# A change to a kernel

A Trainium2 kernel in raw Bass. Each change is traced through the code before it is run; then its result is given, and at the end why.

## The inputs

From the reference program:

~~~python
D_MODEL = 1024
BATCH = 1
SEQ = 256
DEPTH = 2
CHUNK = 64
MEM_LEN = 256
Q_BLOCK = 128
RMS_EPS = 1e-6
NEG_INF = -1e30
FOX_HEAD_DIM = 64
FOX_HEADS = (D_MODEL // 2) // FOX_HEAD_DIM
DIFF_QK_DIM = 64
DIFF_V_DIM = 2 * DIFF_QK_DIM
DIFF_HEADS = (D_MODEL // 2) // DIFF_V_DIM
ATTN_IN_WIDTH = 3 * FOX_HEADS * FOX_HEAD_DIM + FOX_HEADS + DIFF_HEADS * (4 * DIFF_QK_DIM + DIFF_V_DIM)
MLSTM_HEADS = 4
MLSTM_V_DIM = D_MODEL // MLSTM_HEADS
MLSTM_QK_DIM = MLSTM_V_DIM // 2
MLSTM_CONV = 4
MLSTM_IN_WIDTH = 2 * MLSTM_HEADS * MLSTM_QK_DIM + 2 * MLSTM_HEADS * MLSTM_V_DIM + 2 * MLSTM_HEADS
XATTN_HEADS = 4
XATTN_HEAD_DIM = D_MODEL // XATTN_HEADS
D_FF = 256 * math.ceil(8 * D_MODEL / 3 / 256)
FFN_CONV = 3
N_EVEN = (DEPTH + 1) // 2
N_ODD = DEPTH // 2
GRID_W = 64
CTX_LEN = 256
ROPE_BASE = 10000.0
EPS = 1e-6
MLA_HEADS = 8
MLA_NOPE = 64
MLA_ROPE = 32
MLA_QK = MLA_NOPE + MLA_ROPE
MLA_V = 64
MLA_Q_RANK = 384
MLA_KV_RANK = 256
GQA_HEADS = 8
GQA_KV_HEADS = 2
def setup_inputs(seed=0):
    out = dict(first_inputs(seed))
    for name, value in second_inputs(seed + 1).items():
        if name != "x":
            out[name + "_2"] = value
    return out
def setup_inputs(seed=0):
    import zlib
    import numpy as np
    out = dict(_drawn_inputs(seed))
    spreads = {}
    factors = {'mix_norm': 2.738,
     'xattn_norm': 8.0,
     'mem_norm': 8.0,
     'ffn_norm': 3.289,
     'diff_lk1': 8.0,
     'diff_lq2': 8.0,
     'diff_subln': 5.982,
     'mlstm_b_i': 64.0,
     'mlstm_head_norm': 8.0,
     'ffn_conv_b': 3.367,
     'final_norm': 2.994,
     'ctx_2': 3.317,
     'b_mod_2': 4.074,
     'g_norm1_2': 8.0,
     'g_norm2_2': 6.572,
     'g_cq_2': 8.0,
     'g_ckv_2': 8.0,
     'g_qn_mla_2': 8.0,
     'g_kn_mla_2': 8.0,
     'g_qn_gqa_2': 8.0,
     'g_kn_gqa_2': 8.0,
     'conv_b_2': 8.0}
    for name, (base, spread) in spreads.items():
        noise = np.random.default_rng([zlib.crc32(name.encode()), seed]).standard_normal(out[name].shape)
        drawn = base * np.exp(spread * noise) if base else spread * noise
        out[name] = __import__('jax').numpy.asarray(drawn.astype(out[name].dtype))
    for name, factor in factors.items():
        out[name] = (out[name] * factor).astype(out[name].dtype)
    return out
~~~

## The kernel

This version passes the check below. Parts that the changes do not touch are left out, as marked.

~~~python
from contextlib import ExitStack
import numpy as np
import concourse.bass as bass
from concourse import mybir
F32 = mybir.dt.float32
ALU = mybir.AluOpType
ACT = mybir.ActivationFunctionType
AX_X = mybir.AxisListType.X
P = 128
D = 1024
DK = D // P
T = 256
# ... lines 13 to 18 left out
RING = 4
# ... lines 20 to 23 left out
def wide_tiles(name, k_tiles, col, row=0):
    return [(name, row + k * P, col + n * P, P, P) for k in range(k_tiles) for n in range(4)]
def cut(tiles, size=4 * DK):
# ... lines 27 to 74 left out
def ffn_stages(s, up, down):
    tiles = []
# ... lines 77 to 84 left out
        for tiles in slabs:
# ... lines 86 to 135 left out
SUBLN_SCALE = 1.0 / (1.0 - LAMBDA_INIT) ** 2
# ... lines 137 to 143 left out
    def tick(self, sem, *label):
        self.value[sem] = self.value.get(sem, 0) + 1
        assert label not in self.found, label
        self.found[label] = (sem, self.value[sem], 0)
        if self.open is not None:
            self.open.append(label)
        return self.handles[sem], 1
# ... lines 151 to 155 left out
    def of(self, *label, turn=0, back=0):
        if self.known is None:
            return self.handles["tensor_done"], 1
        sem, value, per_turn = self.known[label]
        return self.handles[sem], value + (turn - back) * per_turn if per_turn else value
# ... lines 161 to 166 left out
        self.before = dict(self.c.value)
# ... lines 168 to 180 left out
def two_blocks(nc, x_in, mem_in, ctx_in, c_in, small_in, weights_in, mod_in, out, known):
    table, _ = slab_table()
    cols, n_small = small_columns()
    first_slab = {}
    for g, (stage, _, _) in enumerate(table):
        first_slab.setdefault(stage, g)
    with ExitStack() as ctx:
        def sb(name, shape):
            return ctx.enter_context(nc.sbuf_tensor(name, shape, F32))
# ... lines 190 to 195 left out
        tick, of = C.tick, C.of
        TD, SD, VD, GD = "tensor_done", "scalar_done", "vector_done", "gpsimd_done"
        CD, MD = "conv_done", "mod_done"
        slots = [sb(f"slot{i}", [P, SLOT_TILES * P]) for i in range(2)]
        X = sb("X", [P, DK, 2 * T])
        XN = sb("XN", [P, DK, 2 * T])
        SQ = sb("SQ", [P, DK, 2 * T])
        small = sb("small", [P, n_small])
        arena = sb("arena", [P, ARENA])
        PR = sb("probs", [P, RING, 512])
        PTR = sb("probs_t", [P, 2, 512])
        RT = sb("rms", [P, 2, 512])
        pair_min = sb("pair_min", [P, RING, 4])
        pair_sum = sb("pair_sum", [P, RING, 4])
# ... lines 210 to 215 stand in the diff
        GAIN = sb("modulated_gain", [P, 2, 2, DK, 2])
        PS = ctx.enter_context(nc.psum_tensor("PS", [P, 8, 512], F32))
        def area(at, *shape):
            n = int(np.prod(shape))
            v = arena[:, at:at + n]
            names = " ".join("abc"[:len(shape)])
            return v.rearrange(f"p ({names}) -> p {names}", **{"abc"[i]: shape[i] for i in range(1, len(shape))}) \
                if len(shape) > 1 else v
# ... lines 224 to 231 left out
        OG = area(12288, DK, T)
        H = area(0, FM, 512)
# ... lines 234 to 239 left out
        QN = area(0, 4, 512)
        QR = area(2048, 2, 512)
        KN = area(3072, 4, 512)
        KR = area(5120, 2, 512)
        KRAW = area(6144, 512)
        spare = [area(6656, 3, 512), area(17920, 3, 512)]
        SQ_GQ = [PR[:, 0:2, :], spare[1][:, 0:2, :]]
# ... lines 247 to 251 left out
        QG = area(10240, 4, 512)
        KG = area(12288, 512)
        VG = area(12800, 4, P)
        FR = area(13312, 4, 512)
        OM = area(15360, 4, 512)
        OQ = area(17408, 4, 512)
        OF = SQ[:, 0:4, :]
        CQ = area(15360, 3, 512)
        CKV = area(16896, 2, 512)
        AB = spare[0][:, 0:2, :].rearrange("p r (l e) -> p r l e", l=2)
        Y = area(0, 8, 512)
        GT = PR
# ... lines 264 to 266 left out
        def col(name, i=0, lo=0, hi=P):
            a, n = cols[name]
            assert i < n
            return small[lo:hi, a + i:a + i + 1]
        def eps_col(kind, lo=0, hi=P):
            return col("eps", EPS_OF[kind], lo, hi)
        ident = sm("identity")
# ... lines 274 to 278 left out
        def claim(pe, bank):
            for label in lent.pop(bank, []):
                pe.wait_ge(*of(*label))
        def lend(bank, *labels):
            lent[bank] = list(labels)
# ... lines 284 to 308 left out
        def tensor_norm(pe, s, units, first=0, end=None):
            for u, un in list(enumerate(units))[first:end]:
# ... lines 311 to 317 left out
                for j in pieces:
                    chunks = chunks_of(j)
                    pe.wait_ge(*(of(s, "folded", u) if j == 0 and last > 1 else of(s, "sq", u, j)))
# ... lines 321 to 326 left out
        def scalar_square(act, s, units, u, j):
            src, sq, _ = units[u]["pieces"][j]
            for label in units[u]["ready"][j]:
                act.wait_ge(*of(*label))
            act.activation(sq, src, ACT.Square).then_inc(*tick(SD, s, "sq", u, j))
        def scalar_root(act, s, units, u):
# ... lines 333 to 336 left out
            act.activation(RT[0:un["parts"], u % 2, 0:un["n"]], un["pieces"][0][2][0], ACT.Sqrt)\
                .then_inc(*tick(SD, s, "rt", u))
        def scalar_shifts(act, s, units, u):
            for j, (o, _, _, shift, _) in enumerate(units[u]["outs"]):
                if shift is not None:
                    act.wait_ge(*of(s, "scaled", u, j))
                    act.activation(o, o, ACT.Identity, bias=shift).then_inc(*tick(SD, s, "out", u, j))
        def scalar_norm(act, s, units, after=()):
            for label in after:
                act.wait_ge(*of(*label))
            for u in range(len(units) + 1):
                if u < len(units):
                    if u >= units[u]["ring"]:
                        act.wait_ge(*of(s, "rstd", u - units[u]["ring"]))
# ... lines 351 to 373 left out
        def vector_norm(dve, s, units, outs=True):
# ... lines 375 to 390 left out
            dve.tensor_scalar(w, mean, un["scale"], EPS_VALUE[un["eps"]], ALU.mult, ALU.add)\
# ... lines 392 to 403 left out
        def norm_x(s, src, dst, gain, ready, segs, shift=None, scale=1.0, span=None):
# ... lines 405 to 414 left out
        def tensor_linear(pe, s, jobs, j0=0):
# ... lines 416 to 450 left out
        def reads_linear(eng, sem, which, s, jobs, j0=0):
# ... lines 452 to 461 left out
                    op(eng).then_inc(*tick(sem, s, "read", j, r))
# ... lines 463 to 547 left out
        def w_of(s, what, i, turn, back=0):
# ... lines 549 to 756 left out
        def gpsimd_up_seven(pool, s, n, early=None):
# ... lines 758 to 769 left out
            def body(i, turn, m):
# ... lines 771 to 778 left out
                dst = H[:, m - 1, 0:n] if turn is None else H[:, bass.ds(m - 1, 1), 0:n]
# ... lines 780 to 947 left out
        def tensor_attention(pe, s, units, ready=(), midway=None):
# ... lines 949 to 965 left out
            def turn(u):
                un = units[u]
                bank = TBANK + u % 2
                claim(pe, bank)
                pe.wait_ge(*of(s, "probs", u))
                for a, b in un["blocks"]:
                    mm = pe.transpose(PS[:, bank, b:b + P], PR[:, u % RING, a:a + P], ident)
                mm.then_inc(*tick(TD, s, "turned", u))
                lend(bank, (s, "probs_t", u))
# ... lines 975 to 995 left out
        def scalar_attention(act, s, units, midway=None):
            def exps(u):
# ... lines 998 to 1009 left out
                for i, (c0, c1, _) in enumerate(un["rows"]):
                    op = act.activation(pr[:, c0:c1], src[:, c0:c1], ACT.Exp, bias=st_min[:, u % RING, i:i + 1],
                                        scale=-1.0, accum_out=st_sum[:, u % RING, i:i + 1])
# ... lines 1013 to 1028 left out
        def vector_attention(dve, s, units):
            def minima(u):
# ... lines 1031 to 1036 left out
                if un["kind"] == "mlstm":
                    if u >= RING:
                        dve.wait_ge(*of(s, "turned", u - RING))
# ... lines 1040 to 1044 left out
                if un["rows"][0][2] is not None:
                    if u >= RING:
                        dve.wait_ge(*of(s, "turned", u - RING))
# ... lines 1048 to 1057 left out
            def recip(u):
# ... lines 1059 to 1078 left out
                if un["kind"] == "minus_lambda":
                    dve.wait_ge(*of(s, "rec", u))
                    dve.tensor_scalar(rec, rec, tiny[:, 8:9], None, ALU.mult).then_inc(*tick(VD, s, "rec2", u))
            def copy_t(u):
                un = units[u]
                dve.wait_ge(*of(s, "turned", u))
# ... lines 1085 to 1104 left out
        def tensor_pairs(pe, s, units, ready, early=None, late=None):
# ... lines 1106 to 1116 left out
            def turn(u):
                un = units[u]
                for i in (1, 0):
                    claim(pe, 4 + i)
                    pe.wait_ge(*of(s, "probs", u, i))
                    for a, b in un["blocks"]:
                        mm = pe.transpose(PS[:, 4 + i, b:b + P], PR[:, 2 * (u % 2) + i, a:a + P], ident)
                    mm.then_inc(*tick(TD, s, "turned", u, i))
                    lend(4 + i, (s, "probs_t", u, i))
# ... lines 1126 to 1149 left out
        def scalar_pairs(act, s, units, early=()):
            def exps(u):
                un = units[u]
                act.wait_ge(*of(s, "min", u))
                if u >= 2:
                    act.wait_ge(*of(s, "turned", u - 2, 0))
                if u >= RING:
                    act.wait_ge(*of(s, "rec", u - RING))
                src = PS if un["rows"][0][2] is None else PR
                for i in range(2):
# ... lines 1160 to 1166 stand in the diff
                un = units[u]
                if un["out_last"]:
                    act.wait_ge(*of(s, "values", u))
                    act.activation(un["dst"], PS[:, 6 + un["out"] % 2, 0:T], ACT.Copy)\
                        .then_inc(*tick(SD, s, "out", un["out"]))
            def copy_t(u):
                act.wait_ge(*of(s, "turned", u, 1))
# ... lines 1174 to 1176 left out
                act.activation(PT[u % 2][:, 1, 0:n], PS[:, 5, 0:n], ACT.Copy).then_inc(*tick(SD, s, "probs_t", u, 1))
# ... lines 1178 to 1186 left out
        def vector_pairs(dve, s, units):
            def minima(u):
# ... lines 1189 to 1192 left out
                if units[u]["rows"][0][2] is not None:
                    if u >= 2:
                        dve.wait_ge(*of(s, "turned", u - 2, 0))
                    for i in range(2):
                        for j, (c0, c1, mask) in enumerate(units[u]["rows"]):
                            op = dve.tensor_tensor_reduce(
                                PR[:, 2 * (u % 2) + i, c0:c1], PS[:, 2 * (u % 2) + i, c0:c1], mask, 1.0, BIG, ALU.add,
                                ALU.min, pair_min[:, u % RING, i * n + j:i * n + j + 1])
                    op.then_inc(*tick(VD, s, "min", u))
                    return
# ... lines 1203 to 1209 stand in the diff
                if u >= RING:
                    for i in range(2):
                        dve.wait_ge(*of(s, "probs", u - RING, i))
                dve.reciprocal(pair_rec[:, u % RING, 0:n], pair_sum[:, u % RING, 0:n]).then_inc(*tick(VD, s, "rec", u))
                dve.wait_ge(*of(s, "rec", u))
                if units[u].get("minus_lambda"):
                    second = pair_rec[:, u % RING, n // 2:n]
                    dve.tensor_scalar(second, second, tiny[:, 8:9], None, ALU.mult).then_inc(*tick(VD, s, "rec2", u))
# ... lines 1218 to 1224 left out
            def copy_t(u):
                dve.wait_ge(*of(s, "turned", u, 0))
# ... lines 1227 to 1246 left out
        def feature_jobs(rhs, ready, n_tiles, reads, k_tiles=DK, segs=(0,), bank0=0, width=P, j0=0):
# ... lines 1248 to 1250 left out
            for j in range(n_tiles // per):
                bank = (bank0 + j) % 4
                groups = [(PS[0:width, bank, i * n:(i + 1) * n], [(width, rhs(k), ready(k)) for k in range(k_tiles)])
# ... lines 1254 to 1256 left out
        def copy_op(dst, src):
            return lambda e: e.tensor_copy(dst, src)
        def act_op(dst, src, func=ACT.Copy, **kw):
            return lambda e: e.activation(dst, src, func, **kw)
        def copies(_, bank):
            return PS[:, bank, :].rearrange("p (i t) -> p i t", i=2)
        def tensor_tokens(pe, s, lhs, token_tiles, k_tiles, halves, bank0, cols_n=512, ready=None, between=None, ring=4):
# ... lines 1264 to 1286 left out
        def reads_tokens(act, s, dsts, bank0, cols_n=512, ring=4):
            for j, dst in enumerate(dsts):
# ... lines 1289 to 1292 left out
                act.activation(dst, src, ACT.Copy).then_inc(*tick(SD, s, "tokread", j))
# ... lines 1294 to 1297 left out
        def add_norm(s, units, after=()):
            add(tensor=lambda pe: tensor_norm(pe, s, units), scalar=lambda a: scalar_norm(a, s, units, after),
                vector=lambda d: vector_norm(d, s, units), gpsimd=lambda p: gpsimd_norm(p, s, units))
        def add_linear(s, jobs, j0=0):
# ... lines 1302 to 1304 left out
        def memory_keys(q):
            groups = [(PS[:, 5, i * T:(i + 1) * T],
# ... lines 1307 to 1325 left out
        def add_tokens(s, lhs, token_tiles, k_tiles, halves, bank0, dsts, cols_n=512, ready=None, ring=4):
            add(tensor=lambda pe: tensor_tokens(pe, s, lhs, token_tiles, k_tiles, halves, bank0, cols_n, ready, ring=ring),
                scalar=lambda a: reads_tokens(a, s, dsts, bank0, cols_n, ring))
        def add_attention(s, units, ready=(), midway=(None, None)):
# ... lines 1330 to 1333 left out
        def add_pairs(s, units, ready=(), early=(None, ()), late=None):
# ... lines 1335 to 1337 left out
        def add_ffn(s, block, segs, norm, gate=None, aside=None, halves=None):
            n = T * len(segs)
            early = block == "b"
# ... lines 1341 to 1365 left out
        def add_out(s, rhs, ready, k_tiles, segs, gate=None, needs=None, then=None, mod=None):
            def reads(j, bank):
# ... lines 1368 to 1404 left out
        def add_out_halves(s, rhs, ready, k_tiles, last, gate, norms, x_at, part=seg, seven=None):
# ... lines 1406 to 1408 left out
            bank_of = lambda m: {6: 3, 7: 1}[m] if seven else m % 4
# ... lines 1410 to 1494 left out
        def half_norms(s, gain, before, shift=None):
# ... lines 1496 to 1576 left out
        def lstm_units():
            units = []
            for h in range(4):
# ... lines 1580 to 1589 left out
                bias = [tiny[:, 16 + 4 * i + h:17 + 4 * i + h] for i in range(2)]
# ... lines 1591 to 1598 left out
        def vector_start(dve):
            dve.wait_ge(sems["loaded_rest"], 16)
            dve.memset(tiny[:, 63:64], 0.0).then_inc(sems[CD], PAIRS)
            C.value[CD] = PAIRS
            dve.memset(tiny[:, 62:63], 0.0).then_inc(sems[MD], 1)
            C.value[MD] = 1
# ... lines 1605 to 1614 stand in the diff
            dve.wait_ge(*of("lambda", "difference"))
            dve.tensor_scalar(tiny[:, 8:9], tiny[:, 4:5], -LAMBDA_INIT, None, ALU.add)\
                .then_inc(*tick(VD, "lambda", "ready"))
        def tensor_start(pe):
# ... lines 1619 to 1623 left out
        def scalar_start(act):
            act.wait_ge(sems["loaded_rest"], 16)
            act.wait_ge(*of("lambda", "sums"))
            act.activation(tiny[:, 2:4], PS[:, 5, 0:2], ACT.Exp).then_inc(*tick(SD, "lambda", "exps"))
# ... lines 1628 to 1630 left out
        for l in range(2):
            mixnorm = norm_x(f"mixnorm{l}", X, XN, lambda m, g, l=l: col(f"mix_norm{l}", m), prev_ready, [0])
            if l == 0:
# ... lines 1634 to 1642 left out
                def vector_mem_gain(dve):
                    dve.wait_ge(sems["loaded_mem"], 16)
                    for m in range(DK):
                        dve.tensor_scalar(MEMG[:, m, :], MEM[:, m, :], col("mem_norm0", m), None, ALU.mult)\
                            .then_inc(*tick(VD, "memnorm", "gain", m))
                def vector_mem_rstd(dve):
                    dve.wait_ge(*of("memnorm", "rstd", 0))
# ... lines 1650 to 1678 left out
            if l == 0:
                fw = sm("fox_w").rearrange("p (k h) -> p k h", k=DK)
                gates = dict(bank=4, groups=[(PS[0:8, 4, 0:T], [(fw[:, k, :], xn(k), ready(k)) for k in range(DK)])],
                             reads=[("vector", lambda e: e.tensor_scalar(rows[0:8, 3, :], PS[0:8, 4, 0:T],
# ... lines 1683 to 1703 left out
                un = [dict(pieces=[(O1[:, 4 + h, :], SQ[:, h, 0:T], [SQ[:, h, 0:T]])], parts=P, ones=ones, n=T,
                           scale=SUBLN_SCALE / P, eps="subln", ring=4, spare=OG[:, h, :], ready=[[("fox", "out", 4 + h)]],
# ... lines 1706 to 1715 left out
            else:
# ... lines 1717 to 1768 left out
                def lstm_reads(j, bank):
                    out_ = []
                    for i in range(2):
                        m = 2 * j + i
                        dst = SQ[:, m, 0:T]
                        out_.append(("scalar", act_op(dst, PS[:, bank, i * T:(i + 1) * T], ACT.Copy,
                                                      scale=tap(m, 3))))
# ... lines 1776 to 1795 left out
                def scalar_silu(act):
                    for m in range(0, 8, 2):
                        act.wait_ge(*of("lstmconv", 0, m + 1))
                        dst = (Q1 if m < 4 else K1)[:, m % 4:m % 4 + 2, :]
# ... lines 1800 to 1823 left out
                un = [dict(pieces=[(O1[:, 2 * h:2 * h + 2, :], SQ[:, 2 * h:2 * h + 2, 0:T],
                                    [SQ[:, 2 * h, 0:T], SQ[:, 2 * h + 1, 0:T]])], parts=P, ones=ones, n=T,
                           scale=1.0 / 256, eps="plain", ring=4, spare=Q1[:, 4 + h, :],
# ... lines 1827 to 1842 left out
                def gpsimd_headnorm(pool, un=un):
                    for h in range(4):
                        pool.wait_ge(*of("headnorm", "rstd", h))
# ... lines 1846 to 1889 left out
        for l in range(2):
# ... lines 1891 to 1911 left out
            order = (1, 0) if l == 0 else (0, 1)
            norm_of = ["bnorm0", "bnorm_ctx"] if l == 0 else ["bnorm1x", "bnorm1c"]
            def tensor_kv(pe, s=s, jobs=jobs, order=order, norm_of=norm_of, inside=l == 0):
                w = next_tiles(pe, 4 * DK)
                for g in order:
                    for j in range(4):
# ... lines 1918 to 1933 left out
                        if g == order[1]:
                            lend(j, *[(s, "read", j, r) for r in range(len(jobs[j]["reads"]))])
            add(tensor=tensor_kv, scalar=lambda a, s=s, jobs=jobs: reads_linear(a, SD, "scalar", s, jobs),
                vector=lambda d, s=s, jobs=jobs: reads_linear(d, VD, "vector", s, jobs))
            add_tokens(s, lambda k, t: XN[:, k, t * P:(t + 1) * P], 4, DK, 1, 0,
# ... lines 1939 to 1947 stand in the diff
            else:
                jobs = []
                for j in range(6):
                    tiles = [[0, 1], [2], [3, 4], [5, 6], [7, 8], [9, 10]][j]
                    bank = j % 4
                    groups = [(PS[:, bank, i * T:(i + 1) * T], [(P, xq(k), None) for k in range(DK)])
                              for i in range(len(tiles))]
                    t0, n = tiles[0], len(tiles)
# ... lines 1956 to 1970 stand in the diff
                pe.wait_ge(*of(*ready))
                pe.matmul(PS[:, bank, 0:T], rot, ap[:, 0:T], start=True, stop=True).then_inc(*tick(TD, ro, "rot", name))
                lend(bank, (ro, "sin", name))
            def gpsimd_cos(pool, name, ap, cs, ro=ro):
                pool.wait_ge(*of(ro, "rot", name))
                pool.tensor_tensor(ap[:, 0:T], ap[:, 0:T], cs, ALU.mult).then_inc(*tick(GD, ro, "cos", name))
            def vector_sin(dve, name, tmp, sn, bank, before=None, ro=ro):
                if before:
                    dve.wait_ge(*of(ro, "done", before))
                dve.wait_ge(*of(ro, "rot", name))
                dve.tensor_tensor(tmp, PS[:, bank, 0:T], sn, ALU.mult).then_inc(*tick(VD, ro, "sin", name))
            def gpsimd_done(pool, name, ap, tmp, ro=ro):
                pool.wait_ge(*of(ro, "sin", name))
# ... lines 1984 to 1988 left out
            add_norm_aside(f"kvnorm{l}", [dict(
                pieces=[(CKV, SQ[:, 0:2, :], [SQ[:, 0, :], SQ[:, 1, :]])], parts=P, ones=ones, n=512,
                scale=1.0 / 256, eps="plain", ring=2, ready=[[(f"kv{l}", "read", 1, 0)]],
# ... lines 1992 to 1994 left out
            add(gpsimd=lambda p, cos=gpsimd_cos, done=gpsimd_done, m=rope_m, t=kr_tmp: (cos(p, "KRAW", KRAW, m[1]),
                                                                                        done(p, "KRAW", KRAW, t)),
                vector=lambda d, sin=vector_sin, m=rope_m, t=kr_tmp: sin(d, "KRAW", t, m[2], 5))
            add_norm_aside(f"qnorm{l}", [dict(
                pieces=[(CQ[:, :, 0:nq], SQ[:, 2:5, 0:nq], [SQ[:, i, 0:nq] for i in (2, 3, 4)])], parts=P,
                ones=ones, n=nq, scale=1.0 / 384, eps="plain", ring=2, ready=[[q_read(0), q_read(1), q_read(2)]],
# ... lines 2001 to 2013 stand in the diff
                pe.wait_ge(*of(f"kvnorm{l}", "out", 0, 0))
                pe.wait_ge(*of(f"kvnorm{l}", "out", 0, 1))
                for m in range(4):
                    claim(pe, m)
# ... lines 2018 to 2024 left out
                for h in range(6):
                    claim(pe, h % 4)
                    for k in range(3):
                        mm = pe.matmul(PS[:, h % 4, 0:nq], next_tiles(pe), CQ[:, k, 0:nq], start=k == 0, stop=k == 2)
                        if k < 2:
                            used(mm)
                    finish(mm, s, "q", h)
# ... lines 2032 to 2038 stand in the diff
                        act.activation(KN[:, m, :], PS[:, m, :], ACT.Copy).then_inc(*tick(SD, s, "kread", m))
                reads_tokens(act, s, [VA[:, t, :] for t in range(4)], 0)
                for m in range(4):
# ... lines 2042 to 2050 stand in the diff
                    op.then_inc(*tick(VD, hn, "unused_set"))
                for m in range(0, 4, 2):
# ... lines 2053 to 2060 stand in the diff
                return sm("pick_halves")[:, 6 - 2 * i:38 - 2 * i] if name == "halves" else \
                    sm("pick_quarters")[:, 4 - 4 * i:36 - 4 * i] if name == "quarters" else \
                    sm("pick_all")[:, 8 * i:8 * i + 32]
            stat_groups = [
                [(pick("all", 0), SQ_KR, 512, (f"kv{l}", "read", 2, 0))]
# ... lines 2066 to 2072 stand in the diff
                    stat_groups[g].insert(0, (pick("all", 1), SQ_KR, 512, (f"kv{l}", "read", 2, 0)))
            def tensor_stat(pe, hn=hn, stat_groups=stat_groups, nq=nq):
                claim(pe, STAT)
                if nq < 512:
                    pe.wait_ge(*of(hn, "unused_set"))
                for i in range(7):
                    for g, terms in enumerate(stat_groups):
                        if i < len(terms):
                            lhs, sq, n, label = terms[i]
# ... lines 2082 to 2084 left out
                mm.then_inc(*tick(TD, hn, "stat"))
                lend(STAT, (hn, "w"))
            def scalar_stat(act, hn=hn):
                act.wait_ge(*of(hn, "w"))
                act.activation(RST, WST, ACT.Sqrt).then_inc(*tick(SD, hn, "rt"))
            def vector_stat(dve, hn=hn):
                dve.wait_ge(*of(hn, "stat"))
                dve.tensor_scalar(WST, PS[:, STAT, :], sm("stat")[:, 0:1], sm("stat")[:, 1:2], ALU.mult, ALU.add)\
# ... lines 2093 to 2097 left out
                dve.tensor_tensor(WST, IST, RST, ALU.mult).then_inc(*tick(VD, hn, "t"))
                dve.wait_ge(*of(hn, "t"))
                dve.scalar_tensor_tensor(out=RST, in0=RST, scalar=-0.5, in1=WST, op0=ALU.mult, op1=ALU.mult)\
                    .then_inc(*tick(VD, hn, "rt*t"))
                dve.wait_ge(*of(hn, "rt*t"))
                dve.scalar_tensor_tensor(out=RST, in0=RST, scalar=1.5, in1=WST, op0=ALU.add, op1=ALU.mult)\
# ... lines 2104 to 2125 stand in the diff
                g, _, _, _, heads, _, _, _ = tiles[name, t]
                each = P // heads
                claim(pe, bank)
                pe.wait_ge(*of(hn, "rstd"))
                for i in range(heads):
                    mm = pe.matmul(PS[each * i:each * (i + 1), bank, 0:n], select(32 * g + heads * t + i, each), RST[:, 0:n],
                                   start=True, stop=True, skip_group_check=True)
                mm.then_inc(*tick(TD, hn, "spread", name, t))
                lend(bank, (hn, "out", name, t))
            def vector_out(dve, name, t, hn=hn, ro=ro, tiles=tiles, bank_of=bank_of):
                g, dst, src, n, _, _, gain, _ = tiles[name, t]
                if name == "KR" and t == 0:
                    dve.wait_ge(*of(ro, "done", "KRAW"))
                dve.wait_ge(*of(hn, "spread", name, t))
                dve.scalar_tensor_tensor(out=dst, in0=src, scalar=gain, in1=PS[:, bank_of["S", name, t], 0:n],
                                         op0=ALU.mult, op1=ALU.mult).then_inc(*tick(VD, hn, "out", name, t))
# ... lines 2142 to 2144 left out
            fu = [(g, g4) for g in segs for g4 in range(4)]
# ... lines 2146 to 2169 left out
            def scalar_four(act, u, s4=s4, fu=fu):
                if u < len(fu):
# ... lines 2172 to 2174 left out
                    act.activation(AB[:, u % 2, :, :], PS[:, 4 + u % 2, :].rearrange("p (l e) -> p l e", l=2),
                                   ACT.Copy).then_inc(*tick(SD, s4, "ab", u))
                if 1 <= u <= len(fu):
                    g, g4 = fu[u - 1]
# ... lines 2179 to 2213 stand in the diff
            def gpsimd_heads(pool, tiles=tiles, ropes=ropes, cos=gpsimd_cos, done=gpsimd_done):
                for r, name in enumerate(ropes):
                    cos(pool, name, tiles[name][1], tiles[name][7][1])
                    if r:
                        done(pool, ropes[r - 1], tiles[ropes[r - 1]][1], SIN[(r - 1) % 4])
                done(pool, ropes[-1], tiles[ropes[-1]][1], SIN[(len(ropes) - 1) % 4])
# ... lines 2220 to 2230 left out
            for fam in range(2):
                for t in range(4):
# ... lines 2233 to 2240 left out
                    for g in segs:
                        dst = (OM if fam == 0 else OQ)[:, t, seg[g]]
                        if g == 0:
                            for qt in range(2):
                                sc = score_terms(parts, qt * P, 0, 512, 0)
# ... lines 2246 to 2251 stand in the diff
                            sc = [x for j, (c0, c1) in enumerate(FULL)
                                  for x in score_terms(parts, T + j * P, T, 2 * T, c0)]
# ... lines 2254 to 2259 stand in the diff
                          (f"kv{l}", "tokread", 3)]
            def tensor_four_last(pe, fu=fu, four=tensor_four):
                four(pe, len(fu) - 1)
                four(pe, len(fu))
            scalar_four_last = [lambda a, u=len(fu) - 1 + i, four=scalar_four: four(a, u) for i in range(2)]
            s = f"merge{l}"
            steps = [(t, b) for t in range(4) for b in range(3)]
# ... lines 2267 to 2348 left out
            def scalar_merge(act, s=s, l=l, nq=nq, hq=hq, n_units=len(units)):
                act.wait_ge(*of(f"batt{l}", "turned", n_units - 1, 0))
                def sigmoid(j, src):
                    if j >= 4:
                        act.wait_ge(*of(s, "sum" if steps[j // 2 - 2][1] else "gated", j - 4))
                    act.activation(GT[:, j % 4, 0:nq], src, ACT.Sigmoid).then_inc(*tick(SD, s, "sig", j))
# ... lines 2355 to 2357 left out
                for u in range(1, len(steps)):
                    if l == 0 and u == 2:
                        act.wait_ge(sems["loaded_c"], 16 * 3)
                        act.activation(LATEC, LATEC, ACT.Silu).then_inc(*tick(SD, "late_silu"))
# ... lines 2362 to 2364 left out
                    act.activation(P1C[:, 0:hq], PS[:, BA, 0:hq], ACT.Copy).then_inc(*tick(SD, s, "p1_copied", u))
# ... lines 2366 to 2369 left out
            def vector_merge(dve, s=s, l=l, nq=nq, hq=hq, fu=fu, n_units=len(units), slot_of=merge_slot,
# ... lines 2371 to 2374 left out
                dve.wait_ge(*of(f"four{l}", "b", len(fu) - 1))
# ... lines 2376 to 2381 left out
                for u, (t, b) in enumerate(steps):
# ... lines 2383 to 2415 left out
                    for i in range(2):
# ... lines 2417 to 2419 left out
                        dst = Y[:, 2 * t + i, 0:nq] if b == 0 else GT[:, j % 4, 0:nq]
# ... lines 2421 to 2631 left out
    for _, tiles, at in table:
# ... lines 2633 to 2657 left out
def small_array(inp):
# ... lines 2659 to 2697 left out
    halves, quarters, every = np.zeros((P, 6 + 32)), np.zeros((P, 4 + 32)), np.zeros((P, 40))
# ... lines 2699 to 2704 left out
    stat = np.ones((P, 2))
    for g, (scale, kind) in enumerate(((1 / MLA_QK, "plain"), (1.0, "q_mla"), (1.0, "q_gqa"), (1 / GQA, "plain"))):
# ... lines 2707 to 2742 left out
    for _ in range(2):
# ... lines 2744 to 2753 left out
~~~

## The check

Each version is built for the chip and then run in the instruction-level simulator with its race detector on. The run must end, and the outputs must be finite and agree with the reference within bounds. A version can fail by a data race, a semaphore race, a deadlock, NaN or inf, wrong values, a read of memory that it has not written, or a refusal by the build. The simulator fills memory that was never written with NaN and refuses most reads of bytes that still belong to an earlier tile. The race detector takes semaphore waits and drains, with what follows from them, as order. Queue order serves between TensorE's matmuls and transposes, except in the row-tile case below; on another engine it does not order a compute instruction's write after an earlier compute instruction's read, whatever the distance. It also counts as data races, when nothing orders them, two engines on one PSUM bank and 32-partition quadrant, reads included; two matmuls from different row tiles of one tiling mode into one bank and quadrant; and two Pool instructions in which different Q7 cores both read or both write the same 16 partitions, the cores being counted from each operand's start partition. A wait on an engine's compute instruction covers its earlier compute instructions. Most reads of SBUF or PSUM bytes last written under another tensor's name are refused, padding included.

## Change 1, to the kernel above

~~~diff
--- before.py
+++ after.py
@@ -210,6 +210,7 @@
         pair_rec = sb("pair_rec", [P, RING, 4])
         st_min, st_sum, st_rec = [t[:, :, 0:2] for t in (pair_min, pair_sum, pair_rec)]
         tiny = sb("tiny", [P, 64])
+        QRST = sb("query_rstd", [P, 4, 2, 8])
         rows = arena[0:8, 14336:14336 + 8 * T].rearrange("p (r t) -> p r t", r=8)
         row_of = lambda r: arena[:, 14336 + r * T:14336 + r * T + T]
         MOD = sb("modulation", [P, 2, 48, 2])
@@ -1160,7 +1161,8 @@
                     for j, (c0, c1, _) in enumerate(un["rows"]):
                         r = i * len(un["rows"]) + j
                         op = act.activation(PR[:, 2 * (u % 2) + i, c0:c1], src[:, 2 * (u % 2) + i, c0:c1], ACT.Exp,
-                                            bias=pair_min[:, u % RING, r:r + 1], scale=-1.0,
+                                            bias=pair_min[:, u % RING, r:r + 1],
+                                            scale=un["rstd"][:, j, i:i + 1] if "rstd" in un else -1.0,
                                             accum_out=pair_sum[:, u % RING, r:r + 1])
                 op.then_inc(*tick(SD, s, "exp", u))
             def output(u):
@@ -1203,7 +1205,12 @@
                 src = PS[:, 2 * (u % 2):2 * (u % 2) + 2, :]
                 if n == 2:
                     src = src.rearrange("p b (r k) -> p (b r) k", r=2)
-                dve.tensor_reduce(pair_min[:, u % RING, 0:2 * n], src, AX_X, ALU.min).then_inc(*tick(VD, s, "min", u))
+                top = pair_min[:, u % RING, 0:2 * n]
+                dve.tensor_reduce(top, src, AX_X, ALU.max).then_inc(*tick(VD, s, "max", u))
+                dve.wait_ge(*of(s, "max", u))
+                top = top.rearrange("p (i j) -> p i j", i=2)
+                dve.scalar_tensor_tensor(out=top, in0=top, scalar=-1.0, in1=units[u]["rstd"].rearrange("p j i -> p i j"),
+                                         op0=ALU.mult, op1=ALU.mult).then_inc(*tick(VD, s, "min", u))
             def recip(u):
                 n = 2 * len(units[u]["rows"])
                 dve.wait_ge(*of(s, "exp", u))
@@ -1605,10 +1612,6 @@
             a = cols["diff_l"][0]
             dve.tensor_tensor(tiny[:, 0:2], small[:, a:a + 2], small[:, a + 2:a + 4], ALU.mult)\
                 .then_inc(*tick(VD, "lambda", "products"))
-            for l in range(2):
-                for i, (n, j) in enumerate((("qn_mla", 0), ("qn_mla", 1), ("qn_gqa", 0))):
-                    dve.tensor_scalar(tiny[:, 40 + 3 * l + i:41 + 3 * l + i], col(f"g_{n}{l}", j), -1.0, None,
-                                      ALU.mult).then_inc(*tick(VD, "neg_gain", l, i))
             dve.wait_ge(*of("lambda", "exps"))
             dve.tensor_tensor(tiny[:, 4:5], tiny[:, 3:4], tiny[:, 2:3], ALU.subtract)\
                 .then_inc(*tick(VD, "lambda", "difference"))
@@ -1939,9 +1942,16 @@
                        [VG[:, t, :] for t in range(4)], cols_n=P)
             s = f"q{l}"
             qseg = [0, 1] if l == 0 else [0]
+            def query_reads(j, dst, sq, src, l):
+                def gained(dve):
+                    dve.wait_ge(*of(f"q{l}", "read", j, 0))
+                    return dve.tensor_scalar(dst, src, col(f"g_qn_gqa{l}", 0), None, ALU.mult)
+                return [("scalar", act_op(sq, src, ACT.Square)), ("vector", gained)]
             if l == 0:
-                def q_reads(j, bank):
-                    dst = CQ[:, j, :] if j < 3 else QG[:, j - 3, :] if j < 7 else FR[:, j - 7, :]
+                def q_reads(j, bank, l=l):
+                    if 3 <= j < 7:
+                        return query_reads(j, QG[:, j - 3, :], SQ_GQ[(j - 3) // 2][:, (j - 3) % 2, :], PS[:, bank, :], l)
+                    dst = CQ[:, j, :] if j < 3 else FR[:, j - 7, :]
                     return [("scalar", act_op(dst, PS[:, bank, :]))] if j % 2 else \
                         [("vector", copy_op(dst, PS[:, bank, :]))]
                 jobs = feature_jobs(xq, lambda k: None, 11, q_reads, segs=qseg)
@@ -1956,15 +1966,16 @@
                     dst = CQ[:, t0:t0 + n, 0:T] if t0 < 3 else QG[:, t0 - 3:t0 - 3 + n, 0:T] if t0 < 7 else \
                         FR[:, t0 - 7:t0 - 7 + n, 0:T]
                     src = PS[:, bank, 0:n * T].rearrange("p (i t) -> p i t", t=T)
-                    jobs.append(dict(bank=bank, groups=groups, reads=[
-                        ("scalar", act_op(dst, src)) if j % 2 else ("vector", copy_op(dst, src))]))
+                    jobs.append(dict(bank=bank, groups=groups, reads=query_reads(
+                        j, dst, SQ_GQ[(t0 - 3) // 2][:, :, 0:T], src, l) if 3 <= t0 < 7 else [
+                            ("scalar", act_op(dst, src)) if j % 2 else ("vector", copy_op(dst, src))]))
             q_read = lambda t, s=s, l=l: (s, "read", t if l == 0 else [0, 0, 1][t], 0)
             cq_jobs = 3 if l == 0 else 2
             hn, ro = f"hn{l}", f"rope{l}"
             rope_m = [sm("rot_mla")] + [sm("rope_mla")[:, i * T:(i + 1) * T] for i in range(2)]
             rope_g = [sm("rot_gqa")] + [sm("rope_gqa")[:, i * T:(i + 1) * T] for i in range(2)]
             kg, kn = col(f"g_kn_gqa{l}"), col(f"g_kn_mla{l}", 0)
-            qn, qr, qg = [tiny[:, 40 + 3 * l + i:41 + 3 * l + i] for i in range(3)]
+            qn, qr, qg = [col(f"g_{n}{l}", i) for n, i in (("qn_mla", 0), ("qn_mla", 1), ("qn_gqa", 0))]
             gqa_job = [3, 4, 5, 6] if l == 0 else [2, 2, 3, 3]
             def tensor_rot(pe, name, ap, rot, bank, ready, ro=ro):
                 claim(pe, bank)
@@ -2001,13 +2012,9 @@
                 outs=[(CQ[:, i, 0:nq], CQ[:, i, 0:nq], col(f"g_cq{l}", i), None, slice(0, nq))
                       for i in range(3)])], jobs[cq_jobs])
             add_linear(s, jobs[cq_jobs:], cq_jobs)
-            def scalar_squares_early(act, l=l, hn=hn, nq=nq, gqa_job=gqa_job):
+            def scalar_squares_early(act, l=l, hn=hn):
                 act.wait_ge(*of(f"kv{l}", "read", 3, 0))
                 act.activation(SQ_KG, KG, ACT.Square).then_inc(*tick(SD, hn, "sq", "KG"))
-                for i in range(2):
-                    act.wait_ge(*of(f"q{l}", "read", gqa_job[2 * i + 1], 0))
-                    act.activation(SQ_GQ[i][:, :, 0:nq], QG[:, 2 * i:2 * i + 2, 0:nq], ACT.Square)\
-                        .then_inc(*tick(SD, hn, "sq", "QG", i))
             add(scalar=scalar_squares_early)
             s = f"low{l}"
             def tensor_low(pe, s=s, l=l, nq=nq):
@@ -2032,7 +2039,7 @@
                     lend(h % 4, (s, "qread", h))
             q_dst = [QN[:, h, 0:nq] for h in range(4)] + [QR[:, h, 0:nq] for h in range(2)]
             q_sq = [a[:, 0:nq] for a in SQ_QN + SQ_QR]
-            def scalar_low(act, s=s, nq=nq, hn=hn, q_dst=q_dst, q_sq=q_sq):
+            def scalar_low(act, s=s, nq=nq, hn=hn, q_sq=q_sq):
                 for m in range(4):
                     if m % 2:
                         act.wait_ge(*of(s, "k", m))
@@ -2042,9 +2049,9 @@
                     act.wait_ge(*of(s, "kread", m))
                     act.activation(SQ_KN[m], KN[:, m, :], ACT.Square).then_inc(*tick(SD, hn, "sq", "KN", m))
                 for h in range(6):
-                    act.wait_ge(*of(s, "qread", h))
-                    act.activation(q_sq[h], q_dst[h], ACT.Square).then_inc(*tick(SD, hn, "sq", "Q", h))
-            def vector_low(dve, s=s, l=l, nq=nq, q_dst=q_dst, hn=hn):
+                    act.wait_ge(*of(s, "q", h))
+                    act.activation(q_sq[h], PS[:, h % 4, 0:nq], ACT.Square).then_inc(*tick(SD, hn, "sq", "Q", h))
+            def vector_low(dve, s=s, l=l, nq=nq, q_dst=q_dst, hn=hn, qn=qn, qr=qr):
                 if nq < 512:
                     for g in (1, 2):
                         op = dve.memset(PS[32 * g:32 * g + 32, 7, nq:512], 1.0)
@@ -2053,8 +2060,9 @@
                     dve.wait_ge(*of(s, "k", m))
                     dve.tensor_copy(KN[:, m, :], PS[:, m, :]).then_inc(*tick(VD, s, "kread", m))
                 for h in range(6):
-                    dve.wait_ge(*of(s, "q", h))
-                    dve.tensor_copy(q_dst[h], PS[:, h % 4, 0:nq]).then_inc(*tick(VD, s, "qread", h))
+                    dve.wait_ge(*of(hn, "sq", "Q", h))
+                    dve.tensor_scalar(q_dst[h], PS[:, h % 4, 0:nq], qn if h < 4 else qr, None, ALU.mult)\
+                        .then_inc(*tick(VD, s, "qread", h))
             add(tensor=tensor_low, scalar=scalar_low, vector=vector_low)
             STAT, RST, WST, IST = 7, RT[:, 1, :], PTR[:, 0, :], PTR[:, 1, :]
             def pick(name, i):
@@ -2066,7 +2074,7 @@
                 + [(pick("halves", i), SQ_KN[i], 512, (hn, "sq", "KN", i)) for i in range(4)],
                 [(pick("halves", i), SQ_QN[i][:, 0:nq], nq, (hn, "sq", "Q", i)) for i in range(4)]
                 + [(pick("quarters", i), SQ_QR[i][:, 0:nq], nq, (hn, "sq", "Q", 4 + i)) for i in range(2)],
-                [(pick("halves", i), SQ_GQ[i // 2][:, i % 2, 0:nq], nq, (hn, "sq", "QG", i // 2)) for i in range(4)],
+                [(pick("halves", i), SQ_GQ[i // 2][:, i % 2, 0:nq], nq, (f"q{l}", "read", gqa_job[i], 0)) for i in range(4)],
                 [(pick("halves", 0), SQ_KG, 512, (hn, "sq", "KG"))]]
             if nq < 512:
                 for g in (1, 2):
@@ -2104,22 +2112,35 @@
                     .then_inc(*tick(VD, hn, "rstd"))
             tiles = {("KG", 0): (3, KG, KG, 512, 2, 0, kg, rope_g)}
             for t in range(4):
-                tiles["QG", t] = (2, QG[:, t, 0:nq], QG[:, t, 0:nq], nq, 2, t, qg, rope_g)
-                tiles["QN", t] = (1, QN[:, t, 0:nq], QN[:, t, 0:nq], nq, 2, t, qn, None)
+                tiles["QG", t] = (2, QG[:, t, 0:nq], None, nq, 2, t, None, rope_g)
                 tiles["KN", t] = (0, KN[:, t, :], KN[:, t, :], 512, 2, t, kn, None)
             for t in range(2):
-                tiles["QR", t] = (1, QR[:, t, 0:nq], QR[:, t, 0:nq], nq, 4, t, qr, rope_m)
+                tiles["QR", t] = (1, QR[:, t, 0:nq], None, nq, 4, t, None, rope_m)
                 tiles["KR", t] = (0, KR[:, t, :], KRAW, 512, 4, t, 1.0, None)
-            order = [("S", "KG", 0), ("S", "QG", 0), ("S", "QR", 0), ("S", "KR", 0), ("four",),
-                     ("S", "QG", 1), ("S", "QR", 1), ("S", "KR", 1),
-                     ("R", "KG", 0), ("R", "QG", 0), ("R", "QR", 0), ("four",),
-                     ("S", "QG", 2), ("S", "KN", 0), ("S", "QN", 0), ("R", "QG", 1), ("R", "QR", 1), ("four",),
-                     ("S", "QG", 3), ("S", "KN", 1), ("S", "QN", 1), ("R", "QG", 2), ("four",),
-                     ("S", "KN", 2), ("S", "QN", 2), ("R", "QG", 3), ("four",), ("S", "KN", 3), ("S", "QN", 3)]
-            tasks = [o for o in order if o[0] != "four"]
-            bank_of = {o: u % 4 for u, o in enumerate(tasks)}
+            early = [("R", "QG", 0), ("R", "QG", 1), ("four",), ("R", "QG", 2), ("R", "QG", 3)]
+            middle = [("four",), ("R", "QR", 0), ("four",), ("R", "QR", 1), ("four",)]
+            order = [("S", "KG", 0), ("S", "KR", 0), ("S", "KR", 1), ("turn",), ("four",),
+                     ("S", "KN", 0), ("R", "KG", 0), ("S", "KN", 1), ("four",), ("S", "KN", 2), ("four",), ("S", "KN", 3)]
+            tasks = [o for o in early + middle + order if o[0] != "four"]
+            bank_of = {o: (u + 2) % 4 for u, o in enumerate(tasks)}
             ropes = [o[1:] for o in tasks if o[0] == "R"]
-            SIN = [SQ[:, 4 + i, 0:T] for i in range(4)]
+            SIN = [area(15360 + T * i, T) for i in range(4)]
+            raw_of = lambda name, t, l=l, gqa_job=gqa_job: (f"q{l}", "read", gqa_job[t], 1) if name == "QG" else \
+                (f"low{l}", "qread", 4 + t) if name == "QR" else (f"hn{l}", "out", "KG", 0)
+            def tensor_turn(pe, hn=hn, bank_of=bank_of, nq=nq):
+                bank = bank_of["turn",]
+                claim(pe, bank)
+                pe.wait_ge(*of(hn, "rstd"))
+                for i in range(nq // P):
+                    mm = pe.transpose(PS[:, bank, i * P:(i + 1) * P], RST[:, i * P:(i + 1) * P], ident)
+                mm.then_inc(*tick(TD, hn, "turn"))
+                lend(bank, (hn, "turned"))
+            def vector_turn(dve, hn=hn, bank_of=bank_of, nq=nq):
+                n = nq // P
+                src = PS[:, bank_of["turn",], 0:nq].rearrange("p (i g r) -> p i g r", g=4, r=32)
+                dve.wait_ge(*of(hn, "turn"))
+                dve.tensor_copy(QRST[:, 0:n], src[:, :, 1:3, 0:8]).then_inc(*tick(VD, hn, "turned"))
+                dve.wait_ge(*of(hn, "turned"))
             def tensor_spread(pe, name, t, hn=hn, tiles=tiles, bank_of=bank_of):
                 bank = bank_of["S", name, t]
                 n = tiles[name, t][3]
@@ -2179,35 +2200,40 @@
                     act.wait_ge(*of(s4, "b", u - 1))
                     act.activation(OF[:, g4, seg[g]], PS[:, 6 + (u - 1) % 2, 0:T], ACT.Copy)\
                         .then_inc(*tick(SD, s4, "out", u - 1))
-            lead = 4 if l == 0 else 3
-            def tensor_heads(pe, l=l, fu=fu, order=order, tiles=tiles, bank_of=bank_of, stat=tensor_stat, hn=hn,
-                             spread=tensor_spread, four=tensor_four, rot=tensor_rot, lead=lead):
-                four(pe, 0)
+            def tensor_heads(pe, fu=fu, early=early, middle=middle, order=order, tiles=tiles, bank_of=bank_of,
+                             stat=tensor_stat, spread=tensor_spread, four=tensor_four, rot=tensor_rot, turn=tensor_turn,
+                             raw_of=raw_of):
+                u = 0
+                def steps(part, u):
+                    for o in part:
+                        if o[0] == "S":
+                            spread(pe, *o[1:])
+                        elif o[0] == "turn":
+                            turn(pe)
+                        elif o[0] == "R":
+                            rot(pe, o[1:], tiles[o[1:]][1], tiles[o[1:]][7][0], bank_of[o], raw_of(*o[1:]))
+                        elif u < len(fu) - 1:
+                            four(pe, u)
+                            u += 1
+                    return u
+                u = steps(early, 0)
                 stat(pe)
-                for u in range(1, lead):
-                    four(pe, u)
-                u = lead
-                for o in order:
-                    if o[0] == "S":
-                        spread(pe, *o[1:])
-                    elif o[0] == "R":
-                        _, dst, _, _, _, _, _, rope = tiles[o[1:]]
-                        rot(pe, o[1:], dst, rope[0], bank_of[o], (hn, "out") + o[1:])
-                    elif u < len(fu) - 1:
-                        four(pe, u)
-                        u += 1
+                u = steps(order, steps(middle, u))
                 assert u == len(fu) - 1
             def scalar_heads(act, fu=fu, stat=scalar_stat, four=scalar_four):
                 four(act, 0)
                 stat(act)
                 for u in range(1, len(fu) - 1):
                     four(act, u)
-            def vector_heads(dve, tasks=tasks, tiles=tiles, bank_of=bank_of, ropes=ropes, stat=vector_stat,
-                             out=vector_out, sin=vector_sin):
-                stat(dve)
-                for o in tasks:
+            def vector_heads(dve, early=early, tasks=tasks, tiles=tiles, bank_of=bank_of, ropes=ropes, stat=vector_stat,
+                             out=vector_out, sin=vector_sin, turn=vector_turn):
+                for i, o in enumerate(tasks):
+                    if i == len(early) - 1:
+                        stat(dve)
                     if o[0] == "S":
                         out(dve, *o[1:])
+                    elif o[0] == "turn":
+                        turn(dve)
                     else:
                         r = ropes.index(o[1:])
                         sin(dve, o[1:], SIN[r % 4], tiles[o[1:]][7][2], bank_of[o], ropes[r - 4] if r >= 4 else None)
@@ -2246,6 +2272,7 @@
                                 vals = [(i, 64 * i, 64 * i + 64, qt * P, (qt + 1) * P, v(kt, i), kt * P, kt == 0, kt == 3)
                                         for kt in range(4) for i in range(2)]
                                 units.append(dict(scores=sc, rows=[(0, 512, None)],
+                                                  rstd=QRST[:, qt:qt + 1, fam, 2 * t:2 * t + 2],
                                                   blocks=[(b * P, b * P) for b in range(4)], values=vals, out=n_out,
                                                   out_first=qt == 0, out_last=qt == 1, dst=dst))
                         else:
@@ -2254,6 +2281,7 @@
                             vals = [(i, 64 * i, 64 * i + 64, 0, T, v(2 + kt, i), kt * T, kt == 0, kt == 1)
                                     for kt in range(2) for i in range(2)]
                             units.append(dict(scores=sc, rows=[(c0, c1, None) for c0, c1 in FULL], blocks=FULL_BLOCKS,
+                                              rstd=QRST[:, 2:4, fam, 2 * t:2 * t + 2],
                                               values=vals, out=n_out, out_first=True, out_last=True, dst=dst))
                         n_out += 1
             pair_ready = [(ro, "done", ropes[-1]), (hn, "out", *tasks[-1][1:]), (f"low{l}", "tokread", 3),
~~~

### Trace

1. Hunks in order.
- `QRST`: new SBUF tile [P,4,2,8], 256 bytes per partition.
- `exps`: the scale becomes `un["rstd"][:, j, i:i+1]`.
- `minima`: min becomes max, then a product with -1 and rstd; new tick `"max"`.
- `vector_start`: the negated gains in `tiny[:, 40:46]` go.
- `query_reads`: ACT squares and DVE gains QG straight from PSUM, reads 0 and 1.
- `qn, qr, qg`: now positive columns of `small`.
- `scalar_squares_early`: the QG squares go.
- `scalar_low`/`vector_low`: ACT squares from PSUM, DVE gains after it.
- `stat_groups`: the QG label changes.
- `tiles`, order lists, `bank_of`, `SIN` (now arena 15360..16383), and `tensor_turn`/`vector_turn`.
- heads: the new order.
- units: `rstd` slices of QRST.

2. Algebra. Before, negative gains gave negated scores, with min and scale -1. Now raw scores s, top = max(s), bias = -1·max·rstd, scale = rstd, so exp(rstd·(s - max)). rstd is positive and constant over a head, and rope is linear, so applying it after the scores is equal. The gain still precedes the rope.

3. Index layout. Exp uses r = i·rows + j and reads `rstd[:, j, i:i+1]`. The minima view `top` as `(i j)` with i=2 and rearrange rstd `p j i -> p i j`. For one row: shapes [P,2,1] both. For two rows: [P,2,2] both, and the reduce source `p (b r) k` gives the same order. For g=0, qt picks QRST row 0 or 1; for g=1, rows 2:4 match queries T + j·P. These agree.

4. Turn. RST has partitions 32g + head. A 128-column piece transposed gives columns 32g + r, viewed `(i g r)` with g=4, r=32. `src[:, :, 1:3, 0:8]` takes g=1 (MLA) and g=2 (GQA), eight heads each. `halves` puts QN tile t in rows 2t, 2t+1; `quarters` puts QR tile t in rows 4t..4t+3; both name the same heads. The unit's `fam, 2*t:2*t+2` matches. At l=1, nq=256: two transposes, `QRST[:, 0:2]`, and only units with qt 0,1. Could unused RST rows be NaN? The spread matmuls already contract over RST whole. Closed for NaN.

5. QRST ordering. DVE writes it, then waits on `(hn,"turned")`, so its later product reads landed data. ACT waits on `"min"`, a DVE increment after that write. At l=1 the copy waits on PE's turn, long after PE consumed l=0 probabilities that depended on ACT's exps. Ordered.

6. `"max"` then `"min"` in place: `dve.wait_ge(*of(s,"max",u))` closes the same-engine read after write. A unit without mask and without `rstd` would fail on the key; the printed unmasked units in the heads section all carry it, and masked ones return earlier. The other callers of `add_pairs` are left out.

7. query_reads. DVE's `gained` waits on read (j,0) of ACT, so the two never share the PSUM bank at once. l=0: jobs 3..6, shapes [P,512]. l=1: tiles [3,4] and [5,6] are jobs 2 and 3, shapes [P,2,T]; `gqa_job` is [2,2,3,3]. Does the bank's next claim cover read 1? `tensor_linear` is left out; the printed `tensor_kv` lends every read of `jobs[j]["reads"]`, and `lstm_reads` already returns two. Both reads exist in job order on each engine, ACT first, so no cycle appears.

8. Moved squares. SQ_GQ[1] is `spare[1][:, 0:2]`, arena 17920..18943. The removed block waited on `q read gqa_job[2i+1]`; at l=1 `gqa_job[1]` is 2, a DVE read, which covered DVE's earlier qnorm work. Now ACT writes this region at job 5 (l=0) or job 3 (l=1) after only PE's finish. If qnorm keeps scratch in `spare[1]`, its DVE or Pool readers may not be ordered. The `spare` of both aside norms and the body of `add_norm_aside` are left out, so this stays open and is the chief doubt. SQ_GQ[0] is in PR, whose earlier readers lie behind PE's chain.

9. low. ACT waits on `(s,"q",h)`, DVE on `(hn,"sq","Q",h)`, and PE's bank is lent `(s,"qread",h)`: PE h=4 waits on qread 0. No engine pair overlaps in one bank. Squares precede the gain, as the mean needs. The gain is a [P,1] column of `small`, loaded before `vector_start` proceeds.

10. Banks. tasks in order take 2,3,0,1 (QG), 2,3 (QR), then KG 0, KR 1,2, turn 3, KN0 0, R KG 1, KN 2,3,0. The last query banks of low are 0 and 1, and `claim` waits for each lender. The key `bank_of["turn",]` equals the task tuple.

11. Rope order. PE waits `raw_of`: QG read 1, QR qread 4+t, KG its out. Names match the ticks, including `("hn","out","KG",0)`. Pool's cos waits on rot, which carries the DVE write. SIN r=4 waits for done of rope 0; Pool issues done 0 after cos 1, whose rot precedes the stat, so no cycle. DVE runs four sins, then `stat` at index 4, then QR0; PE runs early, stat, middle. These line up.

12. SIN bytes 15360..16383 hold CQ slices 0 and 1. Is CQ still being read? PE's last query matmul precedes rot in PE order, and sin waits on rot; a wait on a later PE instruction covers it. OM is written by ACT only after `values`, and PE started pairs after `(ro,"done",ropes[-1])`, with KG last. The move also matters: stat's squares, perhaps in SQ, are still unread during the early ropes. The places of the other squares are left out.

13. four. l=0: len(fu)=8, and 1+3+3 fours give u=7. l=1: len(fu)=4, and the guard stops at u=3. Both satisfy the assert. Bank 7 by four(2) comes after stat with `(hn,"w")` lent; ACT's order four 0, stat, four 1 fits PE.

14. Attention inputs. QN comes from DVE qread, earlier than `(hn,"out","KN",3)`; QR and QG are behind Pool's last done. The removed `neg_gain` label has no printed waiter. The copy in `vector_turn` has three free dimensions, fp32, one PSUM input. Pointer scale and bias on ACTIVATE are what the Trainium skill, ScalarE: Activation LUTs, allows as [128,1] operands.

15. Weighing. No printed line leads to a certain fault. The riskiest new access that can be checked is SIN over CQ, closed by `dve.wait_ge(*of(ro, "rot", name))`. The open one is ACT's earlier write of `spare[1]`, which would be a data race if qnorm uses it. The forecast is a pass, with a race as the alternative.

Verdict before the run: it passes the check (chance of passing: 69 in 100).

### Result

The version passed the check. It also gave the right result on a Trainium2 chip.

## Why change 1 passed

A near version failed with a data race:

~~~text
PsumBankConflict: PSUM bank conflict (core 0): DVE READ(PS) and the earlier Activation READ(PS) both use PSUM bank 3, partitions 0-31, and nothing orders them: the earlier instruction is Activation instruction #424 and engine DVE is only synchronized with Activation instructions through #423.
Prior Instruction I-9225 : ACT Activation wait:S[tensor_done]>=453 out=[dt.float32@probs_set:[[2048, 128], [1, 512]]] in=[dt.float32@PS_set+1536:[[4096, 128], [1, 512]], 0, 1, 0] func=ActivationFunctionType.Square  update:S[scalar_done]++1
[cut]
~~~

From that version to this one (the hunks that bear on the fault; 3 others are left out):

~~~diff
--- before.py
+++ after.py
@@ -1943,12 +1943,13 @@
             s = f"q{l}"
             qseg = [0, 1] if l == 0 else [0]
-            def query_reads(dst, sq, src, l):
-                gain = col(f"g_qn_gqa{l}", 0)
-                return [("vector", lambda dve: dve.tensor_scalar(dst, src, gain, None, ALU.mult)),
-                        ("scalar", act_op(sq, src, ACT.Square))]
+            def query_reads(j, dst, sq, src, l):
+                def gained(dve):
+                    dve.wait_ge(*of(f"q{l}", "read", j, 0))
+                    return dve.tensor_scalar(dst, src, col(f"g_qn_gqa{l}", 0), None, ALU.mult)
+                return [("scalar", act_op(sq, src, ACT.Square)), ("vector", gained)]
             if l == 0:
                 def q_reads(j, bank, l=l):
                     if 3 <= j < 7:
-                        return query_reads(QG[:, j - 3, :], SQ_GQ[(j - 3) // 2][:, (j - 3) % 2, :], PS[:, bank, :], l)
+                        return query_reads(j, QG[:, j - 3, :], SQ_GQ[(j - 3) // 2][:, (j - 3) % 2, :], PS[:, bank, :], l)
                     dst = CQ[:, j, :] if j < 3 else FR[:, j - 7, :]
                     return [("scalar", act_op(dst, PS[:, bank, :]))] if j % 2 else \
@@ -1967,5 +1968,5 @@
                     src = PS[:, bank, 0:n * T].rearrange("p (i t) -> p i t", t=T)
                     jobs.append(dict(bank=bank, groups=groups, reads=query_reads(
-                        dst, SQ_GQ[(t0 - 3) // 2][:, :, 0:T], src, l) if 3 <= t0 < 7 else [
+                        j, dst, SQ_GQ[(t0 - 3) // 2][:, :, 0:T], src, l) if 3 <= t0 < 7 else [
                             ("scalar", act_op(dst, src)) if j % 2 else ("vector", copy_op(dst, src))]))
             q_read = lambda t, s=s, l=l: (s, "read", t if l == 0 else [0, 0, 1][t], 0)
@@ -2060,5 +2061,5 @@
                     dve.tensor_copy(KN[:, m, :], PS[:, m, :]).then_inc(*tick(VD, s, "kread", m))
                 for h in range(6):
-                    dve.wait_ge(*of(s, "q", h))
+                    dve.wait_ge(*of(hn, "sq", "Q", h))
                     dve.tensor_scalar(q_dst[h], PS[:, h % 4, 0:nq], qn if h < 4 else qr, None, ALU.mult)\
                         .then_inc(*tick(VD, s, "qread", h))
~~~

Each GQA query tile in PSUM now has two readers on different engines: ACT squares it into `SQ_GQ` and DVE multiplies it by the gain into `QG`. Both depend on the same PE result. Under the check, and under the Trainium skill's PSUM page, two engines in one bank and quadrant must be ordered even when both only read.

`dve.wait_ge(*of(f"q{l}", "read", j, 0))` in `gained` makes DVE start after ACT's square.

The near version returned the two reads with no wait between them. Its message names an ACT `Square` from `PS_set+1536`, which is 1536 / 512 = bank 3, into the first row of `probs_set`. That fits job 3 at l=0, whose output is `SQ_GQ[0][:, 0, :]`. The DVE side is printed only as `READ(PS)`, so it is likely the gain multiply of the same job. DVE was synchronized with ACT only through #423, and the square is #424.

The low-rank queries had the same shape: `dve.wait_ge(*of(s, "q", h))` ordered DVE after PE only. It now reads `dve.wait_ge(*of(hn, "sq", "Q", h))`. A failure at that second place alone was not run.

The passing version also gave the right result on a chip.

The trace in hindsight. The forecast was right. Step 7 decided it for the GQA tiles, with step 9 doing the same for the low-rank ones. One reason in step 9 is false: "Squares precede the gain, as the mean needs". The square reads `PS[:, h % 4, 0:nq]` and the gain writes `q_dst[h]` in SBUF, so the mean is the same in either order; the order is needed for the bank.

Step 8 rested on left-out lines, the body of `add_norm_aside` and its scratch. The pass settles that doubt for the check: no race on `spare[1]` was reported. Step 7's lending in `tensor_linear` was also unseen, and the pass shows no conflict there. The recounted numbers hold: 256 bytes for `QRST`, the banks of step 10, and 7 and 3 in step 13. Step 12 calls 15360..16383 bytes; they are fp32 element offsets into `arena`, and the overlap with CQ slices 0 and 1 is as it says.

To carry over. When a change gives one PSUM result a second reader on another engine, check that one reader waits on the other's increment, since a shared wait on the matmul leaves the two reads unordered in one bank and quadrant.
